# A change to a kernel

A Trainium2 kernel in raw Bass. Each change is traced through the code before it is run; then its result is given, and at the end why.

## The inputs

From the reference program:

~~~python
D_MODEL = 2048
BATCH = 1
SEQ = 256
DEPTH = 2
DEC_BATCH = 8
DEC_SEQ = 8
PAST_LEN = 2048
PAGE_SIZE = 128
N_MIXERS = 2
N_POOL_LAYERS = (DEPTH + 1) // 2
N_MLSTM_LAYERS = DEPTH // 2
POOL_WINDOWS = (2, 4, 8, 16)
N_POOL_GROUPS = len(POOL_WINDOWS)
POOL_GROUP_DIM = D_MODEL // N_POOL_GROUPS
POOL_BUF = max(POOL_WINDOWS) - 1
MLSTM_HEADS = 4
QK_DIM = D_MODEL // 2
V_DIM = D_MODEL
QK_HEAD_DIM = QK_DIM // MLSTM_HEADS
V_HEAD_DIM = V_DIM // MLSTM_HEADS
MLSTM_IN_DIM = 2 * QK_DIM + 2 * V_DIM + 2 * MLSTM_HEADS
CHUNK = 64
GATE_CAP = 15.0
D_FF = 4 * D_MODEL
EPS = 1e-6
kernel_name = "hybrid_pool_mlstm_decoder_step"
_drawn_inputs = setup_inputs
def setup_inputs(seed: int = 0) -> dict:
    key = jax.random.key(seed)
    ks = jax.random.split(key, 20)
    nrm = jax.random.normal
    f32 = jnp.float32
    b_i = 0.1 * nrm(ks[10], (N_MLSTM_LAYERS, MLSTM_HEADS), f32)
    b_f = jnp.linspace(3.0, 6.0, MLSTM_HEADS, dtype=f32)[None, :] + 0.1 * nrm(ks[11], (N_MLSTM_LAYERS, MLSTM_HEADS), f32)
    return {
        "x_prompt": nrm(ks[0], (BATCH, SEQ, D_MODEL), f32),
        "x_sample": nrm(ks[1], (DEC_BATCH, DEC_SEQ, D_MODEL), f32),
        "state_pool": nrm(ks[2], (N_POOL_LAYERS, DEC_BATCH, POOL_BUF, D_MODEL), f32),
        "state_mlstm_C": 0.05 * nrm(ks[3], (N_MLSTM_LAYERS, DEC_BATCH, MLSTM_HEADS, QK_HEAD_DIM, V_HEAD_DIM), f32),
        "state_mlstm_n": 0.1 * nrm(ks[4], (N_MLSTM_LAYERS, DEC_BATCH, MLSTM_HEADS, QK_HEAD_DIM), f32),
        "state_mlstm_m": nrm(ks[5], (N_MLSTM_LAYERS, DEC_BATCH, MLSTM_HEADS), f32),
        "norm_mix": 1.0 + 0.02 * nrm(ks[6], (DEPTH, D_MODEL), f32),
        "norm_ffn": 1.0 + 0.02 * nrm(ks[7], (DEPTH, D_MODEL), f32),
        "norm_final": 1.0 + 0.02 * nrm(ks[8], (D_MODEL,), f32),
        "pool_w": nrm(ks[9], (N_POOL_LAYERS, N_POOL_GROUPS, POOL_GROUP_DIM, POOL_GROUP_DIM), f32) * POOL_GROUP_DIM ** -0.5,
        "pool_scale": 1.0 + 0.02 * nrm(ks[12], (N_POOL_LAYERS, D_MODEL), f32),
        "mlstm_w_in": nrm(ks[13], (N_MLSTM_LAYERS, D_MODEL, MLSTM_IN_DIM), f32) * D_MODEL ** -0.5,
        "mlstm_b_gate": jnp.concatenate([b_i, b_f], axis=-1),
        "mlstm_head_norm": 1.0 + 0.02 * nrm(ks[14], (N_MLSTM_LAYERS, V_DIM), f32),
        "mlstm_w_out": nrm(ks[15], (N_MLSTM_LAYERS, V_DIM, D_MODEL), f32) * V_DIM ** -0.5,
        "ffn_w_up": nrm(ks[16], (DEPTH, D_MODEL, D_FF), f32) * D_MODEL ** -0.5,
        "ffn_w_down": nrm(ks[17], (DEPTH, D_FF, D_MODEL), f32) * D_FF ** -0.5,
    }
def setup_inputs(seed=0):
    import zlib
    import numpy as np
    out = dict(_drawn_inputs(seed))
    spreads = {}
    factors = {}
    for name, (base, spread) in spreads.items():
        noise = np.random.default_rng([zlib.crc32(name.encode()), seed]).standard_normal(out[name].shape)
        drawn = base * np.exp(spread * noise) if base else spread * noise
        out[name] = __import__('jax').numpy.asarray(drawn.astype(out[name].dtype))
    for name, factor in factors.items():
        out[name] = (out[name] * factor).astype(out[name].dtype)
    return out
~~~

## The kernel

This version passes the check below. Parts that the changes do not touch are left out, as marked.

~~~python
from contextlib import ExitStack
import numpy as np
import concourse.bass as bass
from concourse import mybir
F32 = mybir.dt.float32
F32R = mybir.dt.float32r
ACT = mybir.ActivationFunctionType
ALU = mybir.AluOpType
P = 128
D = 2048
KT = D // P
TP, NSEQ, TS = 256, 8, 8
NS = NSEQ * TS
T = TP + NS
TT = 3
ROWS = (P, P, NS)
EPS = 1e-6
RING = 4
CK = 2
NC = 512
MT = NC // P
# ... lines 22 to 25 left out
GROUPS = 4
PAD = 15
NEAR = PAD - TS
BT = P + 16
B0, B1, BS, BP = 0, BT, BT + P, BT + P + NS
B_ALL = BP + NS
# ... lines 32 to 35 left out
GP = 32
# ... lines 37 to 39 left out
V_MIX, V_FFN, V_FIN, V_SCALE, V_HEAD, V_ALL = 0, 32, 64, 80, 96, 112
# ... lines 41 to 86 left out
FILL = {f: n + 1 for n, f in enumerate(fill_list())}
ACT_FILL = {f: n + 1 for n, f in enumerate([f for f in fill_list() if f[0] in ("turn", "updp")])}
DVE_FILL = {f: n + 1 for n, f in enumerate([f for f in fill_list() if f[0] not in ("turn", "updp")])}
X3_USES = {u: n + 1 for n, u in enumerate(["den0", "den1", "ms0", "den2", "ms1", "den3", "ms2", "ms3"])}
ITEMS = [(h, b) for h in range(HEADS) for b in (0, "prompt", *range(1, NSEQ))]
C_SLOTS = 6
ITEM = {it: n for n, it in enumerate(ITEMS)}
def c_slot(h, b):
    return (ITEM[h, b] + C_SLOTS - 1) % C_SLOTS
def c_loads(h, b):
    n = ITEM[h, b]
# ... lines 98 to 105 stand in the diff
def bc(ap, shape):
    return ap.unsqueeze(1).broadcast_to(shape)
def build(nc, A, O):
    with ExitStack() as ctx:
# ... lines 110 to 114 left out
        def sem(name):
            return ctx.enter_context(nc.semaphore(name))
        hT = sb("hT", [P, KT, T])
        w_raw = sb("w_raw", [P, RING, CK, NC])
        w_hi = sb("w_hi", [P, RING, CK, NC], F32R)
        w_lo = sb("w_lo", [P, RING, CK, NC], F32R)
        ident = sb("ident", [P, P])
        one = sb("one", [P, 1])
# ... lines 123 to 134 left out
        rcol = sb("rcol", [P, 4])
# ... lines 136 to 139 left out
        with ExitStack() as r:
            yT = sb("yT", [P, KT, T], F32, r)
# ... lines 142 to 145 left out
        a_hi = sb("a_hi", [P, KT, T], F32R)
        a_lo = sb("a_lo", [P, KT, T], F32R)
        with ExitStack() as r:
            band = sb("band", [P, GROUPS, B_ALL], F32, r)
            pad4 = sb("pad4", [P, BS], F32, r)
            far = sb("far", [P, NC], F32, r)
            gain = sb("gain", [P, D], F32, r)
            junk = sb("junk", [P, D], F32, r)
# ... lines 154 to 173 left out
        with ExitStack() as r:
# ... lines 175 to 186 left out
            qs = sb("qs", [P, 2, NSEQ * GP + GP - TS], F32, r)
# ... lines 188 to 191 left out
            nsum = sb("nsum", [P, 2, 1 + NSEQ], F32, r)
            cols = sb("cols", [P, 6, HEADS], F32, r)
        negm, EW, dec_row = gate_row[:, R_NEGM:R_E], gate_row[:, R_E:R_DEC], gate_row[:, R_DEC:R_WK]
        wk_row = gate_row[:, R_WK:R_ALL]
        rd, r2b, hss = rv, sqt, acc
# ... lines 197 to 208 stand in the diff
        w_in = [sem(f"w_in{i}") for i in range(RING)]
        c_in = [sem(f"c_in{i}") for i in range(C_SLOTS)]
        c_out = [sem(f"c_out{i}") for i in range(C_SLOTS)]
        pool_out = sem("pool_out")
# ... lines 213 to 215 left out
        w_hi_ok = sem("w_hi_ok")
        w_lo_ok = sem("w_lo_ok")
        gemm = sem("gemm")
        evicted = sem("evicted")
        x_sq = sem("x_sq")
# ... lines 221 to 227 stand in the diff
        r_sum = sem("r_sum")
        r_inv = sem("r_inv")
        r_ok = sem("r_ok")
# ... lines 231 to 234 left out
        u_ok = sem("u_ok")
        d_ok = sem("d_ok")
        d_hi_ok = sem("d_hi_ok")
        d_lo_ok = sem("d_lo_ok")
# ... lines 239 to 307 left out
        def vec(n):
            return vecs[:, n:n + 1]
# ... lines 310 to 316 left out
        def query(b, t):
            at = b * GP + (GP - TS) - TS * (b // 2)
# ... lines 319 to 345 left out
        @block.sync
        def _(sp):
            def pool_load(n):
# ... lines 349 to 369 stand in the diff
            def state_load(h, b):
                n = ITEM[h, b]
                if n >= C_SLOTS:
                    sp.wait_ge(c_out[c_slot(h, b)], 16 * (c_stores(h, b) - 1))
                elif c_slot(h, b) == C_SLOTS - 1:
                    sp.wait_ge(w_lo_ok, chunk_no(S_QKV + 7, CH - 1) + 1)
                sp.dma_start(c_at[c_slot(h, b)], c_dram[b, h]).then_inc(c_in[c_slot(h, b)], 16)
            def state_store(h, b):
                if b == "prompt":
# ... lines 379 to 383 left out
            def load_o(a):
                h, c = a // CH, a % CH
                if h < HEADS:
                    sp.wait_ge(w_lo_ok, chunk_no(S_O, a) - A_RING + 1)
                    sp.dma_start(w_raw[:, o_slot(a)], w_qkvo[c][:, :, (8 + h) * NC:(9 + h) * NC]).then_inc(w_in[o_slot(a)], 16)
                else:
                    sp.wait_ge(w_lo_ok, chunk_no(S_OUT, c) - A_RING + 1)
                    sp.dma_start(w_raw[:, c], w_out[c][:, :, 0:NC]).then_inc(w_in[c], 16)
# ... lines 392 to 397 stand in the diff
                    with sp.Fori(0, MT) as j:
                        for c in range(CH):
                            load(s0 + sl * 8 + j, c, w_up[layer][c][:, :, bass.ds(sl * D + j * NC, NC)])
                    with sp.Fori(0, MT) as j:
                        for c in range(CH):
                            load(s0 + 4 + sl * 8 + j, c, w_down[layer][sl, c][:, :, bass.ds(j * NC, NC)])
            ffn(0, S_FFN0)
            with sp.Fori(0, 8) as j:
                for c in range(CH):
                    load(S_QKV + j, c, w_qkvo[c][:, :, bass.ds(j * NC, NC)])
# ... lines 408 to 426 left out
            for c in range(A_RING, CH):
                if c == RING - 1:
                    sp.wait_ge(c_out[C_SLOTS - 1], 16 * len(ITEMS) // C_SLOTS)
                    sp.dma_start(w_raw[:, c], w_out[c][:, :, 0:NC]).then_inc(w_in[c], 16)
# ... lines 431 to 436 left out
            sp.wait_ge(gemm, tile_done(S_END - MT - 1, MT - 1))
            sp.dma_start(fin_gain, A["norm_final"].rearrange("(o d) -> o d", o=1)[:, D - NC:].broadcast_to([P, NC])).then_inc(fin_in, 16)
            for n, t in enumerate(LAST_TILES):
                rows = tok(t)
                sp.wait_ge(y_done, 3 * n + 1)
                sp.dma_start(O["y_last"][rows, :], yrow[0:ROWS[t], t, D - NC:]).then_inc(y_out, 16)
                for i in range(2):
                    at = slice(FT // 2 * ROWS[t] * i, FT // 2 * ROWS[t] * (i + 1))
                    sp.wait_ge(y_done, 3 * n + 2 + i)
                    sp.dma_start(O["y_first"][:, FT * rows.start + at.start:FT * rows.start + at.stop],
                                 yrow[:, t, at]).then_inc(y_out, 16)
# ... lines 448 to 452 left out
            sp.wait_ge(y_out, 16 * 3 * TT)
        @block.gpsimd
        def _(pool):
# ... lines 456 to 469 left out
            def draw(g):
                w = 2 << g
                link(pool.memset(band[:, g, :], 1.0 / w))
                for n in range(w - 1):
                    link(pool.memset(band[:, g, n:n + 1], 1.0 / (n + 1)))
                for rows, at, n in ((slice(0, P), B0, P + 16), (slice(0, P), B1, P), (slice(0, NS), BS, NS)):
                    select(band[rows, g, at:at + n], [[1, n]], -1)
                    if w < TS or n > NS:
                        select(band[rows, g, at:at + n], [[-1, n]], 1, base=w - 1)
                same = band[0:NS, g, BS:BP].rearrange("p (b t) -> p b t", t=TS)
                select(same, [[-TS, NSEQ], [0, TS]], 1)
                if w > TS:
                    past = band[0:NS, g, BP:BP + NS].rearrange("p (b t) -> p b t", t=TS)
                    select(past, [[-TS, NSEQ], [-1, TS]], 1)
                    select(past, [[TS, NSEQ], [0, TS]], -1, base=TS - 1)
                near = band[NS:P, g, BS:BP].rearrange("p (b t) -> p b t", t=TS)
                select(near, [[-NEAR, NSEQ], [-1, TS]], 1, base=w - TS)
                if w > TS:
                    select(near, [[-NEAR, NSEQ], [0, TS]], 1)
                select(near, [[NEAR, NSEQ], [0, TS]], -1, base=NEAR - 1)
                own = band[0:NS, g, BS:BP]
                link(pool.tensor_tensor(own, own, ident[0:NS, 0:NS], ALU.subtract))
                two = band[:, g, 0:2 * BT].rearrange("p (a n) -> p a n", n=BT)[:, :, 0:P]
                pool.tensor_tensor(two, two, bc(ident[:, :], [P, 2, P]), ALU.subtract).then_inc(band_drawn, 1)
                pool.wait_ge(band_drawn, g + 1)
            def rooted(g):
                for t in range(2):
# ... lines 497 to 505 stand in the diff
            for k in range(KT):
                pool.wait_ge(sq_ok, k + 1)
                pool.tensor_tensor(acc[:, :], acc[:, :], sq0(k), ALU.add).then_inc(ssq_ok, 1)
# ... lines 509 to 512 left out
            for at in (0, NS):
                rows = slice(at, at + NS)
                select(causal_s[rows, :], [[1, NS]], -1, fill=NEG)
                select(causal_s[rows, :].rearrange("p (b t) -> p b t", t=TS), [[-TS, NSEQ], [0, TS]], 1, fill=NEG)
            link(pool.memset(parts[:, :, :], 1.0))
            for n in range(4):
                rows = slice(n * GP, (n + 1) * GP)
# ... lines 520 to 526 left out
            with nc.allow_non_contiguous_dma("a few values"):
                pool.dma_start(bgate[:, :], A["mlstm_b_gate"][0].rearrange("(g h) -> h g", h=HEADS)).then_inc(small_in, 16)
                pool.dma_start(m0[:, :], A["state_mlstm_m"][0].rearrange("b h -> h b")).then_inc(small_in, 16)
            def squares(j, base, tiles=KT):
# ... lines 531 to 533 left out
                for k in range(tiles):
                    pool.wait_ge(evicted, base + k + 1)
                    pool.tensor_tensor(sqt[:, :], hT[:, k, :], hT[:, k, :], ALU.mult).then_inc(sq_ok, 1)
# ... lines 537 to 539 left out
            pool.wait_ge(tail_ok, GROUPS)
            pool.wait_ge(u_ok, GROUPS)
# ... lines 542 to 548 left out
            def hidden_tiles(first, s, k0):
                for m in range(MT):
                    hi = a_hi[:, bass.ds(k0 + m, 1), :]
                    lo = a_lo[:, bass.ds(k0 + m, 1), :]
                    pool.wait_ge(evicted, tiles_out(s, m))
                    pool.tensor_tensor(sq[:, m % 2], relu[:, m], relu[:, m], ALU.mult).then_inc(a_sq_ok, 1)
# ... lines 555 to 561 stand in the diff
            pool.memset(gw[:, :, :].bitcast(F32), 0.0).then_inc(gw_lo_ok, 1)
            ffn(0, S_FFN0)
            pool.wait_ge(gw_hi_ok, 2)
            pool.wait_ge(gw_lo_ok, 1)
            for n, (hi, lo) in enumerate(GATE_COLS):
                pool.tensor_tensor(gw[:, :, lo:lo + HEADS], gw_raw[:, :, n * HEADS:(n + 1) * HEADS],
                                   gw[:, :, hi:hi + HEADS].bitcast(F32), ALU.subtract).then_inc(gw_lo_ok, 1)
            squares(1, MT * GROUPS + MT * (S_QKV - MT))
# ... lines 570 to 573 left out
            pool.dma_start(nT[:, :, :, :].rearrange("p h t b -> p (h t b)"), A["n_cols"]).then_inc(small_in, 16)
# ... lines 575 to 606 left out
            def rows_of(h):
# ... lines 608 to 610 left out
                pool.dma_start(gate_row[:, :], head_gates[h:h + 1, :].broadcast_to([P, R_ALL])).then_inc(rows_in, 16)
# ... lines 612 to 660 left out
        def _(act):
            shift = [0] * RING
            def split(s, c):
# ... lines 664 to 666 left out
                if isinstance(s, int) and s == S_OUT and c == RING - 1:
                    act.wait_ge(gemm, used(S_QKV + 7, CH - 1))
                else:
                    act.wait_ge(gemm, used_before(s, c))
                act.activation(w_hi[:, c % RING], w_raw[:, c % RING], ACT.Copy).then_inc(w_hi_ok, 1)
            def split_o(a):
# ... lines 673 to 675 left out
                act.wait_ge(gemm, o_used(a))
                act.activation(w_hi[:, o_slot(a)], w_raw[:, o_slot(a)], ACT.Copy).then_inc(w_hi_ok, 1)
            def split_pool(n):
                act.wait_ge(w_in[n % RING], 16 * (n // RING + 1))
                if n >= RING:
                    act.wait_ge(gemm, pool_used((n - RING) // 2, n % 2))
                act.activation(w_hi[:, n % RING], w_raw[:, n % RING], ACT.Copy).then_inc(w_hi_ok, 1)
# ... lines 683 to 706 left out
            def square(t):
                act.wait_ge(x_in[t], 16)
                if t:
                    act.wait_ge(x_sq, t)
                act.activation(junk[0:ROWS[t], 0:D // 2], xrow[0:ROWS[t], t, 0:D // 2], ACT.Square, scale=D ** -0.5,
                               accum_out=xcol[0:ROWS[t], t:t + 1]).then_inc(x_sq, 1)
            def tile_root(t):
                act.wait_ge(r0_inv, 2 * t + 2)
                r = rcol[0:ROWS[t], t:t + 1]
                act.activation(r, r, ACT.Sqrt).then_inc(r0_ok, 1)
            def op_split(j, k, scale):
# ... lines 718 to 748 stand in the diff
                if g + 1 < GROUPS:
                    for i in TURN:
                        d_hi(g + 1, i)
                for k in done:
                    if k >= SQ_RING:
                        act.wait_ge(ssq_ok, k - SQ_RING + 1)
                    act.activation(sq0(k), hT[:, k, :], ACT.Square).then_inc(sq_ok, 1)
            def hidden(s, first, k0):
                def after(m):
                    act.wait_ge(evicted, tiles_out(s, m))
                    act.activation(a_hi[:, bass.ds(k0 + m, 1), :], relu[:, m:m + 1], ACT.Square).then_inc(a_hi_ok, 1)
                return after
            def norm_op(s, j, col):
                def after(m):
                    act.wait_ge(evicted, tiles_out(s, m))
# ... lines 764 to 781 left out
            for j in range(MT):
                s = S_QKV - MT + j
                slab(s, norm_op(s, 1, V_MIX + KT))
                if j == 0:
                    act.wait_ge(small_in, 48)
                    act.wait_ge(gw_lo_ok, 1)
                    for n, (hi, lo) in enumerate(GATE_COLS):
                        act.activation(gw[:, :, hi:hi + HEADS], gw_raw[:, :, n * HEADS:(n + 1) * HEADS],
                                       ACT.Copy).then_inc(gw_hi_ok, 1)
            slab(S_QKV, None, {6: lambda: root(2, Rb[:, :], rv[:, :])})
            def gate_logs():
                act.wait_ge(gz_ok, 6)
                act.activation(grow[:, :], gz[:, 0, :], ACT.Tanh, scale=1.0 / CAP, bias=bgate[:, 0:1]).then_inc(tanh_ok, 1)
                act.activation(gz[:, 1, :], gz[:, 1, :], ACT.Tanh, scale=1.0 / CAP, bias=bgate[:, 1:2]).then_inc(act_c, 1)
                act.wait_ge(act_c, 1)
                act.activation(gz[:, 1, :], gz[:, 1, :], ACT.Exp, scale=-CAP).then_inc(tanh_ok, 1)
# ... lines 798 to 806 left out
            def prep(h, i):
                p = h % 2
                if i < TT:
# ... lines 810 to 813 left out
                    rows = slice(0, P) if i < 2 else half_of(h)
# ... lines 815 to 843 left out
            def key(h, b):
# ... lines 845 to 850 left out
                act.activation(kwb[:, b % 2, :], k3[:, g, :].bitcast(F32), ACT.Copy,
                               scale=parts[:, (2 * h + g) % 4, b % 4:b % 4 + 1]).then_inc(kwb_ok, 1)
# ... lines 853 to 924 left out
            for n, t in enumerate(LAST_TILES):
                rows, r = slice(0, ROWS[t]), rcol[0:ROWS[t], t:t + 1]
# ... lines 927 to 935 left out
        def _(v):
# ... lines 937 to 941 left out
            def lo_of(slot):
                v.tensor_tensor(w_lo[:, slot], w_raw[:, slot], w_hi[:, slot].bitcast(F32), ALU.subtract).then_inc(w_lo_ok, 1)
            def split(s, c):
                v.wait_ge(w_hi_ok, chunk_no(s, c) + 1)
                lo_of(c % RING)
            def split_o(a):
                if a >= CH * HEADS:
                    return split(S_OUT, a - CH * HEADS)
                v.wait_ge(w_hi_ok, chunk_no(S_O, a) + 1)
                lo_of(o_slot(a))
            def split_pool(n):
                v.wait_ge(w_hi_ok, n + 1)
                lo_of(n % RING)
            def slab(s, evict, mid=None, last=False):
# ... lines 956 to 970 left out
                for m in range(MT):
                    v.wait_ge(gemm, tile_done(s, m))
# ... lines 973 to 977 left out
            def half_square(t):
                v.wait_ge(x_in[t], 16)
# ... lines 980 to 984 left out
            def tile_inverse(t):
                v.wait_ge(x_sq, t + 1)
                v.wait_ge(x_sqv, t + 1)
                rows = slice(0, ROWS[t])
                r = rcol[rows, t:t + 1]
                v.scalar_tensor_tensor(out=r, in0=xcol[rows, t:t + 1], scalar=EPS, in1=scol[rows, t:t + 1], op0=ALU.add,
                                       op1=ALU.add).then_inc(r0_inv, 1)
                v.wait_ge(r0_inv, 2 * t + 1)
                v.reciprocal(r, r).then_inc(r0_inv, 1)
# ... lines 994 to 1002 stand in the diff
                if i == 0:
                    ins = v.tensor_tensor(a_lo[:, k:k + MT, TP:T], sample_part(X[0]), a_hi[:, k:k + MT, TP:T].bitcast(F32),
                                          ALU.subtract)
                ins.then_inc(d_lo_ok, 1)
            def op_split(j, k, col):
                v.wait_ge(op_hi_ok, KT * j + k + 1)
# ... lines 1009 to 1036 stand in the diff
                for m in range(MT):
                    k = MT * g + m
# ... lines 1039 to 1050 stand in the diff
                    for i in TURN:
                        d_lo(g + 1, i)
                split_pool(2 * g + 2) if g < GROUPS - 1 else split(0, 0)
            op_split(0, 1, V_FFN)
            pooled(GROUPS - 1)
# ... lines 1056 to 1058 left out
            split(0, LEAD - 1)
            for k in (4, 5):
                op_split(0, k, V_FFN)
            def op_splits(i):
# ... lines 1063 to 1072 stand in the diff
            def hidden(s, first):
                def evict(m):
                    if not (isinstance(first, int) and first == 0):
                        v.wait_ge(a_lo_ok, first + m - 3)
                        v.wait_ge(a_hi_ok, first + m - 3)
                    v.scalar_tensor_tensor(out=relu[:, m], in0=G[:, m, 0:T], scalar=0.0, in1=Rb[:, :], op0=ALU.max,
                                           op1=ALU.mult).then_inc(evicted, 1)
                return evict
            def add(k0):
                def evict(m):
                    h = hT[:, bass.ds(k0 + m, 1), :]
                    v.tensor_tensor(h, G[:, m:m + 1, 0:T], h, ALU.add).then_inc(evicted, 1)
                return evict
            def add_norm(s, j, col):
                k0 = (s % 4) * MT
                def evict(m):
                    h = hT[:, k0 + m, :]
                    v.tensor_tensor(h, G[:, m, 0:T], h, ALU.add).then_inc(evicted, 1)
# ... lines 1091 to 1129 left out
            def gate_rows():
# ... lines 1131 to 1133 left out
                for n, ends in enumerate(GATE_COLS):
                    for out, at in zip((gz, gz_low), ends):
                        rows = slice(at, at + HEADS)
# ... lines 1137 to 1323 left out
            for n, t in enumerate(LAST_TILES):
                rows, r = slice(0, ROWS[t]), rcol[0:ROWS[t], t:t + 1]
                v.wait_ge(last_done, n + 1)
                if t == 2:
                    v.wait_ge(half_ok, 1)
                    v.tensor_tensor(s_half, G[0:NS, t, :], s_half, ALU.add).then_inc(both_ok, 1)
# ... lines 1330 to 1334 left out
                v.scalar_tensor_tensor(out=yrow[rows, t, D - NC:], in0=s_half if t == 2 else G[rows, t, :], scalar=r,
                                       in1=fin_gain[rows, :], op0=ALU.mult, op1=ALU.mult).then_inc(y_done, 1)
                v.wait_ge(r_wide, n + 1)
                for i in range(2):
                    half = slice(FT // 2 * i, FT // 2 * (i + 1))
                    out = yrow[:, t, FT // 2 * ROWS[t] * i:FT // 2 * ROWS[t] * (i + 1)].rearrange("p (a r) -> p a r", r=ROWS[t])
                    v.tensor_tensor(out, yT[:, half, tok(t)], bc(X[t][:, 0:ROWS[t]], [P, FT // 2, ROWS[t]]), ALU.mult).then_inc(y_done, 1)
        @block.tensor
        def _(pe):
            def chunk(slot, hi, lo, k0, first, last, tile=None, ready=None, halfway=None, piece_at=MT // 2):
                for m in range(MT):
# ... lines 1346 to 1358 left out
                    if last:
                        ins.then_inc(gemm, 1)
                if not last:
                    ins.then_inc(gemm, 1)
            def slab(s, hi, lo, ready=None, mid=None):
                for c in range(CH):
                    pe.wait_ge(w_lo_ok, chunk_no(s, c) + 1)
                    free = (lambda m: pe.wait_ge(evicted, s * MT + (MT * (GROUPS - 1) + m + 1))) if c == 0 else None
                    chunk(c % RING, hi, lo, CK * c, c == 0, c == CH - 1, free, ready)
                    if mid:
# ... lines 1369 to 1383 stand in the diff
                    at = slice(TP + i * NS, TP + (i + 1) * NS)
                    ins = pe.matmul(X[0][:, at], xrow[0:rows, 2, features(g, i)], band[0:rows, g, BS:BP], start=False,
                                    stop=g < GROUPS - 1, skip_group_check=True)
                    if g == GROUPS - 1:
                        ins = pe.matmul(X[0][:, at], far[0:NS, i * P:(i + 1) * P], band[0:NS, g, BP:BP + NS], start=False,
# ... lines 1389 to 1429 stand in the diff
            def norm_sum(j):
                pe.wait_ge(ssq_ok, KT * j + KT)
                pe.matmul(X[3][:, 0:T], ones, acc[:, :], start=True, stop=True).then_inc(r_sum, 1)
# ... lines 1433 to 1465 left out
            def bank_free(f):
                done = order[:order.index(f)]
# ... lines 1468 to 1472 left out
            def token_gates():
# ... lines 1474 to 1476 left out
                for t in range(TT):
                    for n, row in enumerate((grow[:, tok(t)], gates[:, R_WK + t * P:R_WK + t * P + ROWS[t]])):
                        at = 4 * (2 * t + n)
                        for r in range(0, P, ROWS[t]):
                            ins = pe.matmul(X[0][r:r + ROWS[t], at:at + HEADS], row, eye, start=at == 0, stop=True,
                                            skip_group_check=True)
# ... lines 1483 to 1513 left out
            def samples_turned(h):
                pe.wait_ge(hs_kept, h + 1)
                for n in range(4):
                    ins = pe.matmul(X[2][:, n * NS:(n + 1) * NS], hs[:, n * P:(n + 1) * P], fold[:, :], start=True, stop=True,
                                    skip_group_check=True)
# ... lines 1519 to 1525 left out
            def num(h):
                bank_free(("num", h, 0))
                for n in range(4):
                    w = slice(n * P, (n + 1) * P)
                    at = (n % 2) * TP
                    pe.matmul(X[n // 2][:, at:at + TP], kvp[:, 0, w], ST[:, 0:TP], start=n % 2 == 0, stop=False,
                              skip_group_check=True)
                    ins = pe.matmul(X[n // 2][:, at + P:at + TP], kvp[:, 1, w], ST[:, TP:384], start=False, stop=True,
                                    skip_group_check=True)
# ... lines 1535 to 1554 left out
            for h in range(HEADS):
                p = h % 2
                for c in range(CH):
                    s = S_O + h
                    pe.wait_ge(w_lo_ok, chunk_no(s, c) + 1)
                    free = (lambda m: pe.wait_ge(evicted, tiles_out(s - 1, m))) if c == 0 else None
# ... lines 1561 to 1564 left out
                    if c == 0:
# ... lines 1566 to 1568 left out
                        pe.matmul(X[2][:, :], ST[half_of(h), 384:512], kvs[half_of(h), 0:DV], start=True, stop=False,
                                  skip_group_check=True)
# ... lines 1571 to 1592 left out
            def token_sums(x, first, last):
                for t in range(TT):
                    ins = pe.matmul(X[3][0:ROWS[t], t:t + 1], x[:, tok(t)], one[:, 0:1], start=first and t == 0, stop=last,
                                    skip_group_check=True)
# ... lines 1597 to 1601 left out
            def tokens(t, c, end=False):
                for i in range(CK):
                    k, at = CK * c + i, c % RING
                    first, last = c == 0 and i == 0, end and i == CK - 1
                    if t == 2:
                        pe.matmul(G[:, t, :], s_pair[:, k, :], w_hi[:, at, i, :], start=first, stop=False,
                                  skip_group_check=True)
                        ins = pe.matmul(G[:, t, :], s_pair[:, k, :], w_lo[:, at, i, :], start=False, stop=last,
                                        skip_group_check=True)
                    else:
                        pe.matmul(G[:, t, :], a_hi[:, k, tok(t)], w_hi[:, at, i, :], start=first, stop=False,
                                  skip_group_check=True)
                        pe.matmul(G[:, t, :], a_lo[:, k, tok(t)], w_hi[:, at, i, :], start=False, stop=False,
                                  skip_group_check=True)
                        ins = pe.matmul(G[:, t, :], a_hi[:, k, tok(t)], w_lo[:, at, i, :], start=False, stop=last,
                                        skip_group_check=True)
# ... lines 1618 to 1639 left out
            for n, t in enumerate(LAST_TILES):
                for c in range(CH - RING, CH):
                    if n == 0:
                        pe.wait_ge(w_lo_ok, chunk_no(s, c) + 1)
# ... lines 1644 to 1657 left out
    for at, n in ((0, P), (P, P), (TP, NS)):
# ... lines 1659 to 1665 left out
def kernel(**inputs):
# ... lines 1667 to 1669 left out
    arrays, ins, outs = {}, {}, {}
    for name in _INS:
        a = np.ascontiguousarray(inputs[name])
        arrays[f"in_{name}"] = a
        ins[name] = nc.dram_tensor(f"in_{name}", a.shape, F32, kind="ExternalInput").ap()
    x = np.concatenate([np.asarray(inputs["x_prompt"]).reshape(TP, D), np.asarray(inputs["x_sample"]).reshape(NS, D)])
    rows = [np.asarray(inputs[name]).reshape(-1, P) for name in ("norm_mix", "norm_ffn", "norm_final", "pool_scale", "mlstm_head_norm")]
    state = np.asarray(inputs["state_pool"])[0]
# ... lines 1678 to 1684 stand in the diff
        ins[name] = nc.dram_tensor(f"in_{name}", a.shape, F32, kind="ExternalInput").ap()
    for name, shape in _OUTS:
        outs[name] = nc.dram_tensor(f"out_{name}", shape, F32, kind="ExternalOutput").ap()
    build(nc, ins, outs)
    r = run_bass_kernel_spmd(nc, [arrays], core_ids=[0])
    return results(r.results[0])
~~~

## The check

Each version is built for the chip and then run in the instruction-level simulator with its race detector on. The run must end, and the outputs must be finite and agree with the reference within bounds. A version can fail by a data race, a semaphore race, a deadlock, NaN or inf, wrong values, a read of memory that it has not written, or a refusal by the build. The simulator fills memory that was never written with NaN and refuses most reads of bytes that still belong to an earlier tile.

## Change 1, to the kernel above

~~~diff
--- before.py
+++ after.py
@@ -98,8 +98,12 @@
     return sum(1 for m in range(n % C_SLOTS, n + 1, C_SLOTS) if ITEMS[m][1] != "prompt")
 def c_stores(h, b):
     return ITEM[h, b] // C_SLOTS + 1
-WARM = (13, 5, 8, 6)
+WARM = (22, 4)
+FIRST = (1, 2, 3, 0)
 TURN = (1, 0, 2, 3)
+XS = TP + NS + NSEQ * NEAR
+SPARE = 8
+Z_BANK = (0, 1, 3)
 SQ_RING = 6
 LAST_TILES = (2, 0, 1)
 FT = KT - MT
@@ -197,12 +201,26 @@
         fin_gain = yT[:, 12:14, :].rearrange("p a t -> p (a t)")[:, 0:NC]
         s_half = yT[:, 14:16, :].rearrange("p a t -> p (a t)")[0:NS, 0:NC]
         s_pair = op_lo[:, :, 0:2 * NS]
+        near = yT[:, 10, 0:MT * NSEQ * NEAR].rearrange("p (k r) -> p k r", r=NSEQ * NEAR)
+        z_rows = yT[:, 11:16, :].rearrange("p a t -> p (a t)")[:, 0:TT * NC].rearrange("p (t n) -> p t n", n=NC)
+        xs_hi, xs_lo = (x[:, SPARE:SPARE + MT + 1, :].rearrange("p a t -> p (a t)")[:, 0:MT * XS].rearrange("p (k r) -> p k r", r=XS)
+                        for x in (a_hi, a_lo))
+        gain_row = junk[0:1, :]
         c_at = [*(cst[:, i] for i in range(C_SLOTS - 1)), w_raw[:, RING - 1]]
         G = ctx.enter_context(nc.psum_tensor("G", [P, MT, 512], F32))
         X = [ctx.enter_context(nc.psum_tensor(f"X{i}", [P, 512], F32)) for i in range(4)]
         x_in = [sem(f"x_in{t}") for t in range(TT)]
         far_in = sem("far_in")
-        gain_in = [sem(f"gain_in{i}") for i in range(2)]
+        near_in = sem("near_in")
+        row_in = sem("row_in")
+        gain_wide = sem("gain_wide")
+        gain_act = sem("gain_act")
+        gain_dve = sem("gain_dve")
+        xs_hi_ok = sem("xs_hi_ok")
+        xs_lo_ok = sem("xs_lo_ok")
+        z_ok = sem("z_ok")
+        z_act = sem("z_act")
+        z_dve = sem("z_dve")
         h_in = [sem(f"h_in{g}") for g in range(GROUPS)]
         vecs_in = sem("vecs_in")
         small_in = sem("small_in")
@@ -221,7 +239,7 @@
         x_sqv = sem("x_sqv")
         old_out = sem("old_out")
         band_drawn = sem("band_drawn")
-        band0_ok = sem("band0_ok")
+        band1_ok = sem("band1_ok")
         band_ok = sem("band_ok")
         r0_inv = sem("r0_inv")
         r0_ok = sem("r0_ok")
@@ -349,21 +367,22 @@
                 sp.dma_start(w_raw[:, n % RING], w_pool[n // 2, n % 2]).then_inc(w_in[n % RING], 16)
             def residual_load(g):
                 sp.dma_start(hT[:, MT * g:MT * g + MT, :], A["x_cols"][:, MT * g:MT * g + MT, :]).then_inc(h_in[g], 16)
-            for t in range(TT):
+            def row_load(t):
                 src = A["x_prompt"][0, t * P:(t + 1) * P, :] if t < 2 else A["sample_rows"]
                 sp.dma_start(xrow[:, t, :], src).then_inc(x_in[t], 16)
-            sp.dma_start(gain[:, 0:NC], A["mix_rows"][:, 0:NC]).then_inc(gain_in[0], 16)
+            sp.dma_start(gain_row, A["norm_mix"][0:1, :]).then_inc(row_in, 16)
+            pool_load(0)
             sp.dma_start(vecs[:, :], A["vec_cols"]).then_inc(vecs_in, 16)
-            pool_load(0)
+            residual_load(0)
+            sp.dma_start(near, A["near_cols"]).then_inc(near_in, 16)
+            row_load(0)
             pool_load(1)
-            residual_load(0)
-            sp.dma_start(gain[:, NC:], A["mix_rows"][:, NC:]).then_inc(gain_in[1], 16)
+            row_load(1)
+            row_load(2)
             pool_load(2)
             pool_load(3)
             residual_load(1)
             sp.dma_start(far[0:NS, :], A["state_far"]).then_inc(far_in, 16)
-            residual_load(2)
-            residual_load(3)
             def load(s, c, src):
                 sp.wait_ge(w_lo_ok, chunk_no(s, c) - RING + 1)
                 sp.dma_start(w_raw[:, c % RING], src).then_inc(w_in[c % RING], 16)
@@ -392,6 +411,8 @@
             for n in range(RING, 2 * GROUPS):
                 sp.wait_ge(w_lo_ok, n - RING + 1)
                 pool_load(n)
+                if n % 2:
+                    residual_load(n // 2)
             sp.dma_start(O["pool_old"], A["state_pool"][0, :, TS:PAD, :]).then_inc(old_out, 16)
             def ffn(layer, s0):
                 with sp.Fori(0, SLICES) as sl:
@@ -497,9 +518,10 @@
                     at = slice((B0, B1)[t], (B1, BS)[t])
                     pool.wait_ge(r0_ok, t + 1)
                     pool.tensor_scalar(band[:, g, at], band[:, g, at], rcol[:, t:t + 1], None, ALU.mult).then_inc(band_ok, 1)
-                    pool.wait_ge(band_ok, 2 * (g - 1) + t + 1)
+                    pool.wait_ge(band_ok, 2 * (g - 2) + t + 1)
             draw(0)
-            for g in range(1, GROUPS):
+            draw(1)
+            for g in range(2, GROUPS):
                 draw(g)
                 rooted(g)
             link(pool.memset(acc[:, :], 0.0))
@@ -555,7 +577,7 @@
                     pool.wait_ge(a_sq_ok, first + m + 1)
                     pool.wait_ge(a_hi_ok, first + m + 1)
                     pool.tensor_tensor(lo, sq[:, m % 2:m % 2 + 1], hi.bitcast(F32), ALU.subtract).then_inc(a_lo_ok, 1)
-            pool.wait_ge(d_lo_ok, KT)
+            pool.wait_ge(d_lo_ok, KT - MT)
             pool.wait_ge(pool_out, 16 * 2)
             with nc.allow_non_contiguous_dma("8 columns"):
                 pool.dma_start(gw_raw[:, :, :], w_gate).then_inc(small_in, 16)
@@ -718,31 +740,51 @@
                 act.activation(op_hi[:, k, :], hT[:, k, :], ACT.Copy, scale=scale).then_inc(op_hi_ok, 1)
             def d_hi(g, i):
                 k = MT * g + i
-                n = (1, 2, 3, 0).index(i) if g == 0 else TURN.index(i)
-                act.wait_ge(d_ok, MT * g + n + 1)
+                n = (TURN if g > 1 else FIRST).index(i)
+                act.wait_ge(d_ok, MT * (g - 1) + n + 1)
                 ins = act.activation(a_hi[:, k, 0:TP], X[i][:, 0:TP], ACT.Copy, scale=vec(V_MIX + k))
                 if i == 0:
                     ins = act.activation(a_hi[:, k:k + MT, TP:T], sample_part(X[0]), ACT.Copy)
                 ins.then_inc(d_hi_ok, 1)
+            def xs_split(k):
+                act.activation(xs_hi[:, k, 0:T], hT[:, k, :], ACT.Copy, scale=vec(V_MIX + k)).then_inc(xs_hi_ok, 1)
+            def z_out(t):
+                rows = slice(0, XS - TP if t == 2 else P)
+                act.wait_ge(z_ok, t + 1)
+                act.wait_ge(r0_ok, t + 1)
+                act.activation(z_rows[rows, t, :], G[rows, Z_BANK[t], :], ACT.Copy, scale=rcol[rows, t:t + 1]).then_inc(z_act, 1)
+            for n in range(2):
+                act.wait_ge(gain_wide, n + 1)
+                act.activation(gain[:, n * NC:(n + 1) * NC], X[n][:, :], ACT.Copy).then_inc(gain_act, 1)
+            split_pool(0)
+            act.wait_ge(vecs_in, 16)
+            act.wait_ge(h_in[0], 16)
+            xs_split(0)
+            xs_split(1)
+            act.wait_ge(near_in, 16)
+            act.activation(xs_hi[:, :, T:], near, ACT.Copy).then_inc(xs_hi_ok, 1)
+            xs_split(2)
+            xs_split(3)
             square(0)
+            split_pool(1)
             tile_root(0)
             square(1)
             tile_root(1)
             square(2)
-            act.wait_ge(vecs_in, 16)
-            d_hi(0, 1)
+            z_out(0)
             tile_root(2)
-            split_pool(0)
-            for i in TURN[1:]:
-                d_hi(0, i)
-            split_pool(1)
-            for g in range(GROUPS + 1):
+            z_out(2)
+            split_pool(2)
+            for i in FIRST:
+                d_hi(1, i)
+            split_pool(3)
+            for g in range(1, GROUPS + 1):
                 if g < GROUPS:
                     for n in (2 * g + 2, 2 * g + 3):
                         split_pool(n) if n < 8 else split(0, n - 8)
                 else:
                     split(0, LEAD - 1)
-                done = range(MT * (g - 1), MT * g) if g else ()
+                done = range(MT * (g - 1), MT * g)
                 for k in done:
                     act.wait_ge(evicted, k + 1)
                     op_split(0, k, vec(V_FFN + k))
@@ -994,9 +1036,13 @@
             def rooted(t):
                 at = slice((B0, B1)[t], (B1, BS)[t])
                 v.wait_ge(r0_ok, t + 1)
-                v.tensor_scalar(band[:, 0, at], band[:, 0, at], rcol[:, t:t + 1], None, ALU.mult).then_inc(band0_ok, 1)
+                v.tensor_scalar(band[:, 1, at], band[:, 1, at], rcol[:, t:t + 1], None, ALU.mult).then_inc(band1_ok, 1)
+            def xs_split(k):
+                v.wait_ge(xs_hi_ok, (1, 2, 4, 5)[k])
+                v.scalar_tensor_tensor(out=xs_lo[:, k, 0:T], in0=hT[:, k, :], scalar=vec(V_MIX + k),
+                                       in1=xs_hi[:, k, 0:T].bitcast(F32), op0=ALU.mult, op1=ALU.subtract).then_inc(xs_lo_ok, 1)
             def d_lo(g, i):
-                k, n = MT * g + i, MT * g + TURN.index(i)
+                k, n = MT * g + i, MT * (g - 1) + (TURN if g > 1 else FIRST).index(i)
                 v.wait_ge(d_hi_ok, n + 1)
                 ins = v.scalar_tensor_tensor(out=a_lo[:, k, 0:TP], in0=X[i][:, 0:TP], scalar=vec(V_MIX + k),
                                              in1=a_hi[:, k, 0:TP].bitcast(F32), op0=ALU.mult, op1=ALU.subtract)
@@ -1009,28 +1055,38 @@
                 v.scalar_tensor_tensor(out=op_lo[:, k, :], in0=hT[:, k, :], scalar=vec(col + k),
                                        in1=op_hi[:, k, :].bitcast(F32), op0=ALU.mult, op1=ALU.subtract).then_inc(op_lo_ok, 1)
             v.wait_ge(consts, 1)
+            for n in range(2, 4):
+                v.wait_ge(gain_wide, n + 1)
+                v.tensor_copy(gain[:, n * NC:(n + 1) * NC], X[n][:, :]).then_inc(gain_dve, 1)
+            v.wait_ge(vecs_in, 16)
+            v.wait_ge(h_in[0], 16)
+            xs_split(0)
+            xs_split(1)
+            v.wait_ge(xs_hi_ok, 3)
+            v.tensor_tensor(xs_lo[:, :, T:], near, xs_hi[:, :, T:].bitcast(F32), ALU.subtract).then_inc(xs_lo_ok, 1)
+            split_pool(0)
+            xs_split(2)
+            xs_split(3)
             half_square(0)
             tile_inverse(0)
-            v.wait_ge(band_drawn, 1)
-            rooted(0)
+            split_pool(1)
             half_square(1)
             tile_inverse(1)
-            rooted(1)
             half_square(2)
             tile_inverse(2)
+            v.wait_ge(band_drawn, 2)
+            rooted(0)
+            rooted(1)
+            v.wait_ge(z_ok, 2)
+            v.tensor_scalar(z_rows[:, 1, :], G[:, Z_BANK[1], :], rcol[:, 1:2], None, ALU.mult).then_inc(z_dve, 1)
             def samples(g):
                 cols = slice(g * NC, (g + 1) * NC)
                 x = xrow[0:NS, 2, cols]
-                v.wait_ge(gain_in[1 if g else 0], 16)
+                v.wait_ge(gain_act, 2)
+                v.wait_ge(gain_dve, 2)
                 v.scalar_tensor_tensor(out=x, in0=x, scalar=rcol[0:NS, 2:3], in1=gain[0:NS, cols], op0=ALU.mult,
                                        op1=ALU.mult).then_inc(u_ok, 1)
             v.wait_ge(r0_ok, 3)
-            samples(0)
-            v.wait_ge(vecs_in, 16)
-            d_lo(0, 1)
-            split_pool(0)
-            for i in TURN[1:]:
-                d_lo(0, i)
             samples(1)
             def pooled(g):
                 v.wait_ge(h_in[g], 16)
@@ -1039,12 +1095,18 @@
                     v.wait_ge(gemm, pool_tile(g, m))
                     v.scalar_tensor_tensor(out=hT[:, k, :], in0=G[:, m, 0:T], scalar=vec(V_SCALE + k), in1=hT[:, k, :],
                                            op0=ALU.mult, op1=ALU.add).then_inc(evicted, 1)
-            for g in range(GROUPS):
-                if g:
+            for i in FIRST[:-1]:
+                d_lo(1, i)
+            split_pool(2)
+            pooled(0)
+            d_lo(1, 0)
+            samples(2)
+            for g in range(1, GROUPS):
+                if g > 1:
                     pooled(g - 1)
                 split_pool(2 * g + 1)
-                if g < 2:
-                    samples(g + 2)
+                if g == 1:
+                    samples(3)
                 if g == 2:
                     op_split(0, 0, V_FFN)
                 if g + 1 < GROUPS:
@@ -1063,10 +1125,12 @@
                 def two():
                     for k in (6 + 2 * i, 7 + 2 * i):
                         op_split(0, k, V_FFN)
+                    if i == 0:
+                        samples(0)
                     if i:
                         cols = slice((i - 1) * NC, i * NC)
                         x = xrow[P - GP:P, 1, cols]
-                        v.wait_ge(d_ok, KT)
+                        v.wait_ge(d_ok, KT - MT)
                         v.scalar_tensor_tensor(out=x, in0=x, scalar=rcol[P - GP:P, 1:2], in1=gain[P - GP:P, cols], op0=ALU.mult,
                                                op1=ALU.mult).then_inc(tail_ok, 1)
                 return two
@@ -1369,15 +1433,50 @@
                         mid(c)
             def keep_warm(n):
                 for _ in range(n):
-                    pe.matmul(G[:, 0, 0:P], ident[:, :], ident[:, :], start=True, stop=True)
+                    pe.matmul(G[:, 2, 0:P], ident[:, :], ident[:, :], start=True, stop=True)
             pe.wait_ge(consts, 1)
             keep_warm(9)
+            pe.wait_ge(row_in, 16)
+            for n in range(4):
+                pe.matmul(X[n][:, :], one[0:1, 0:1].broadcast_to([1, P]), gain_row[:, n * NC:(n + 1) * NC], start=True,
+                          stop=True).then_inc(gain_wide, 1)
+            keep_warm(WARM[0])
+            def features_first(c):
+                pe.wait_ge(w_hi_ok, c + 1)
+                for n, (w, x) in enumerate(((w_hi, xs_hi), (w_hi, xs_lo), (w_lo, xs_hi))):
+                    if n == 2:
+                        pe.wait_ge(w_lo_ok, c + 1)
+                    for i in range(CK):
+                        k = CK * c + i
+                        if n < 2:
+                            pe.wait_ge(xs_lo_ok if n else xs_hi_ok, (1, 2, 4, 5)[k])
+                        for t in range(TT):
+                            if t == 2 and n < 2 and c == 0:
+                                pe.wait_ge(xs_lo_ok if n else xs_hi_ok, 3)
+                            at = slice(t * P, t * P + P if t < 2 else XS)
+                            ins = pe.matmul(G[0:at.stop - at.start, Z_BANK[t], :], x[:, k, at], w[:, c, i, :], start=n == k == 0,
+                                            stop=n == 2 and k == MT - 1)
+                            if n == 2 and k == MT - 1:
+                                ins.then_inc(z_ok, 1)
+                if c == 0:
+                    ins.then_inc(gemm, 1)
+            for c in range(2):
+                features_first(c)
+            keep_warm(WARM[1])
             def features(g, i):
                 return slice((MT * g + i) * P, (MT * g + i + 1) * P)
             def prompt(g, i, t):
                 at, b = ((slice(0, BT), B0), (slice(P, TP), B1))[t]
                 return pe.matmul(X[i][:, at], xrow[:, t, features(g, i)], band[:, g, b:b + at.stop - at.start], start=t == 0,
                                  stop=t == 1, skip_group_check=True)
+            def pooled_prompt(m):
+                w = slice(m * P, (m + 1) * P)
+                pe.matmul(G[:, m, 0:BT], z_rows[:, 0, w], band[:, 0, B0:B0 + BT], start=True, stop=False, skip_group_check=True)
+                pe.matmul(G[:, m, P:TP], z_rows[:, 1, w], band[:, 0, B1:B1 + P], start=False, stop=True, skip_group_check=True)
+            def pooled_samples(m):
+                rows = slice(0, NS + NSEQ * NEAR)
+                pe.matmul(G[:, m, TP:T], z_rows[rows, 2, m * P:(m + 1) * P], band[rows, 0, BS:BP], start=False, stop=True,
+                          skip_group_check=True).then_inc(gemm, 1)
             def samples(g):
                 rows = NS + NSEQ * NEAR
                 for i in range(MT):
@@ -1389,41 +1488,45 @@
                                         stop=True, skip_group_check=True)
                 ins.then_inc(d_ok, 1)
             def differences(g):
-                pe.wait_ge(band_ok, 2 * g)
-                pe.wait_ge(u_ok, g + 1)
+                pe.wait_ge(band_ok, 2 * (g - 1))
+                pe.wait_ge(u_ok, g)
                 if g == GROUPS - 1:
                     pe.wait_ge(far_in, 16)
                 for n, i in enumerate(TURN):
-                    pe.wait_ge(d_lo_ok, MT * (g - 1) + n + 1)
+                    pe.wait_ge(d_lo_ok, MT * (g - 2) + (n + 1 if g > 2 else MT))
                     prompt(g, i, 0)
                     ins = prompt(g, i, 1)
                     if i:
                         ins.then_inc(d_ok, 1)
                     else:
                         samples(g)
-            keep_warm(WARM[0])
-            pe.wait_ge(x_in[0], 16)
-            pe.wait_ge(band0_ok, 1)
-            for i in range(MT):
-                prompt(0, i, 0)
-            keep_warm(WARM[1])
-            pe.wait_ge(x_in[1], 16)
-            pe.wait_ge(band0_ok, 2)
-            for i in (1, 2, 3, 0):
-                ins = prompt(0, i, 1)
+            pe.wait_ge(band_drawn, 1)
+            pe.wait_ge(z_act, 1)
+            pe.wait_ge(z_dve, 1)
+            for m in range(MT - 1):
+                pooled_prompt(m)
+            for t in range(TT):
+                pe.wait_ge(x_in[t], 16)
+            pe.wait_ge(gain_act, 2)
+            pe.wait_ge(gain_dve, 2)
+            pe.wait_ge(band1_ok, 2)
+            for i in FIRST:
+                prompt(1, i, 0)
+                ins = prompt(1, i, 1)
                 if i:
                     ins.then_inc(d_ok, 1)
-            keep_warm(WARM[2])
-            pe.wait_ge(x_in[2], 16)
+            pe.wait_ge(z_act, 2)
+            pooled_prompt(MT - 1)
+            for m in range(MT):
+                pooled_samples(m)
             pe.wait_ge(u_ok, 1)
-            samples(0)
-            keep_warm(WARM[3])
-            for g in range(GROUPS):
+            samples(1)
+            for g in range(1, GROUPS):
                 for c in range(2):
                     n = 2 * g + c
-                    pe.wait_ge(d_lo_ok, MT * g + (4 if c else 2))
+                    pe.wait_ge(d_lo_ok, MT * (g - 1) + (2 if g > 1 and c == 0 else 4))
                     pe.wait_ge(w_lo_ok, n + 1)
-                    free = (lambda m: pe.wait_ge(evicted, MT * (g - 1) + m + 1)) if g and c == 0 else None
+                    free = (lambda m: pe.wait_ge(evicted, MT * (g - 1) + m + 1)) if c == 0 else None
                     chunk(n % RING, a_hi, a_lo, 4 * g + CK * c, c == 0, c == 1, free)
                     if c == 0 and g + 1 < GROUPS:
                         differences(g + 1)
@@ -1678,7 +1781,7 @@
     n_cols = np.zeros((P, HEADS, 2, 1 + NSEQ), np.float32)
     n_cols[:, :, :, 1:] = np.asarray(inputs["state_mlstm_n"])[0].reshape(NSEQ, HEADS, 2, P).transpose(3, 1, 2, 0)
     for name, a in (("x_cols", x.reshape(T, KT, P).transpose(2, 1, 0)), ("vec_cols", np.concatenate(rows).T),
-                    ("mix_rows", np.broadcast_to(np.asarray(inputs["norm_mix"])[0:1], (P, D))),
+                    ("near_cols", state[:, TS:, 0:NC].reshape(NSEQ * NEAR, MT, P).transpose(2, 1, 0)),
                     ("sample_rows", np.concatenate([x[TP:], state[:, TS:].reshape(NSEQ * NEAR, D), np.zeros((TS, D), np.float32)])),
                     ("n_cols", n_cols.reshape(P, -1)), ("state_far", state[:, 0:TS, D - NC:].reshape(NS, NC))):
         arrays[f"in_{name}"] = np.ascontiguousarray(a)
~~~

### Trace

1. Hunks in order.
- Constants: WARM, FIRST, XS = 256+64+56 = 376, SPARE, Z_BANK = (0,1,3).
- Views: `near` (yT slab 10), `z_rows` (yT 11..15), `xs_hi`/`xs_lo` (a_hi/a_lo from slab 8), `gain_row` (junk row 0).
- Semaphores: ten added, `gain_in` removed, `band0_ok` becomes `band1_ok`.
- SP loads are reordered, and residuals 2 and 3 move behind pool loads 5 and 7.
- Pool: bands 0 and 1 are left unscaled there, `band_ok` restarts at g=2, and the `d_lo_ok` wait is now 12.
- ACT: gain copies, xs splits, `z_out`, and group loops from 1.
- DVE: gain copies, xs_lo, band 1 scaling, z tile 1, `samples` order 1,2,3,0.
- PE: gain broadcast, `features_first`, `pooled_prompt`, `pooled_samples`, and new waits.
- Host: `near_cols` replaces `mix_rows`.

2. Gain. One matmul per X bank has K=1, M=128, N=512, so one full bank. The stationary is a step-0 view of `one`, after `consts`, and both operands are fp32 in SBUF. ACT copies X[0], X[1] after `gain_wide` 1, 2; DVE copies X[2], X[3] after 3, 4. Does overwriting junk race with the PE read of `gain_row`? ACT's `square` writes columns 0:1024, read by matmuls 0 and 1, which its own waits cover. DVE has waited for 4, so all four reads are finished before its `half_square`. X is next written by `prompt(1, ...)` after `gain_act` 2 and `gain_dve` 2. Closed.

3. Views. MT*XS = 1504 elements fit in 5*320 = 1600. They cover slabs 8..12. `d_hi(1)` writes slabs 4..7. `d_hi(2)` writes 8..11 only after `d_ok` 5, posted by a PE matmul after `features_first`; matmuls complete in program order. `d_hi(3)` reaches slab 12 later still. `near` needs 224 of 320. `z_rows` needs 1536 of 1600. What shares yT's bytes stands in omitted lines and cannot be judged.

4. xs counts. ACT posts k0→1, k1→2, near→3, k2→4, k3→5; the tuple `(1, 2, 4, 5)[k]` agrees. DVE posts `xs_lo_ok` in the same order. For c=0, t=2 the PE waits for 3 before reading the near columns; for c=1 it already needs 4. DVE reads `near` without `near_in`, but `v.wait_ge(xs_hi_ok, 3)` follows ACT's wait on it. Host `near_cols` is [P,4,56], which matches the view; row order b*7+j matches the band rows 64..119.

5. `features_first`. Start is `n == k == 0`, so once per bank 0, 1, 3. The three groups sit in different banks, so no clear crosses them. M is 128, 128, 120 with N=512. Last products at c=1, n=2, k=3 post `z_ok` 1, 2, 3. For c=0 the final matmul has k=1, so it carries only `gemm` 1. Four `pooled_samples` bring `gemm` to 5, the usual one plus MT.
Does slot 0 get overwritten early? `split_pool(4)` needs the group-0 chunk-0 count, posted after its last w_lo product. Slot 1 follows the tile counts, later than chunk 1's reads.

6. G banks. `keep_warm` uses bank 2, outside Z_BANK. ACT reads banks 0 and 3, DVE bank 1. `pooled_prompt(0..2)` begins after `z_act` 1 and `z_dve` 1, while ACT may still read bank 3. Bank 3 is written only after `z_act` 2. Start on columns 0:144 clears the bank's bits; 128:256 then adds on 128:144 and overwrites the rest; 256:320 overwrites. This matches the PSUM page of the Trainium skill on per-column bits. DVE's `pooled(0)` reads bank m after that bank's `gemm` tile, while PE is on a later bank.

7. Algebra. Band mixes tokens and W mixes features, so the order may be exchanged. Prompt rows are scaled by `rcol` in z, and band 0 stays unscaled. The near rows must be unscaled state, yet `z_out(2)` runs `rows = slice(0, XS - TP ...)`, 0:120, with `scale=rcol[rows, 2:3]`. `tile_inverse(2)` writes only rows 0:64. Who writes rcol[64:120, 2]? It needs 1.0. The Pool prologue before `consts` (456 to 469) is left out. The preceding version makes DVE wait for `consts` immediately before `half_square` and `tile_inverse`, although those printed operations need no drawn constant, which is consistent with a Pool fill of a DVE column tensor such as rcol. No printed line shows the fill or its value. This remains open, not a finding.

8. ACT/DVE/PE cycle test. PE chunk 0 needs `w_hi_ok` 1 (ACT, after gain) and `w_lo_ok` 1 (DVE, after near). Chunk 1 needs `w_hi_ok` 2, after `square(0)`, and `w_lo_ok` 2, after `tile_inverse(0)`, which needs from ACT only x_sq 1. ACT's `z_out(0)` needs `z_ok` 1, already reachable. `tile_root(2)` needs `r0_inv` 6, posted by DVE before any z wait. DVE's `rooted` needs `band_drawn` 2, and Pool draws 0 and 1 without waiting for roots. PE then has `band1_ok` 2, and `u_ok` 1 from `samples(1)`. DVE `d_lo(1,1..3)` needs `d_hi_ok` 1..3, reached without group-1 samples. No cycle.

9. Group 1. `d_ok` posts i=1,2,3 then 0, matching FIRST in both `d_hi` and `d_lo`. DVE runs `pooled(0)` before `d_lo(1, 0)`, and all four `gemm` tiles precede `samples(1)` on PE, so that is reachable. PE chunk 2 waits `d_lo_ok` 4, `w_lo_ok` 3 and `evicted` m+1. `differences(2)` waits `band_ok` 2, `u_ok` 2, `d_lo_ok` 4, so every X bank is drained.

10. Later groups. Group 2 waits `d_lo_ok` 6, TURN's i=1 and 0, exactly k=8, 9; its second chunk needs 8. `differences(3)` steps through 5..8, with `band_ok` 4 and `u_ok` 3. Totals are 12 for `d_ok` and `d_lo_ok`, agreeing with both `KT - MT` waits. Splits are ACT 0..3, then 4,5 / 6,7 / 8,9; DVE 0,1,2 then 3,4 / 5,6 / 7 and `split(0, 0)`. Complete and in order.

11. SP. Loads 4..7 need `w_lo_ok` 1..4. Load 7 needs `split_pool(3)`, which comes after `pooled(0)` and waits for no later residual. Residual 2 follows load 5, needed by `pooled(2)` at g=3. No cycle.

12. Moved `samples(0)`. It posts `u_ok` 4; Pool's `u_ok` 4 wait covers the xrow output. PE no longer reads group 0 of xrow, and the group-0 squares precede `r0_ok` 3. The tail rows wait for `d_ok` 12, after the last prompt read.

13. Weighing. Orders, counts, banks and PSUM flags close on printed lines. The riskiest new access is rcol[64:120, 2] in `z_out(2)`. If unfilled, `z_out(2)` would read memory that the kernel has not written, on every schedule. Its fill is unseen, and the `consts` wait is only indirect support. No printed line proves a failure, so the forecast is a pass with that reservation.

Verdict before the run: it passes the check (chance of passing: 66 in 100).

### Result

The version passed the check. It also gave the right result on a Trainium2 chip.

## Why change 1 passed

A near version deadlocked:

~~~text
DeadlockException: Deadlock detected!
simulate(): machine quiescent with 17 timeline(s) still parked — deadlock:
  core 0 I-1141: parked on SemWait { wait: SyncWait { sync_type: semaphore, id: 158, ant_name: Some("tail_ok"), wait_mode: sem_ge_imm, wait_value: Some(4), wait_reg: None }, receive_overhead_ns: 8 }
  core 0 I-13490: parked on SemWait { wait: SyncWait { sync_type: semaphore, id: 141, ant_name: Some("w_lo_ok"), wait_mode: sem_ge_reg, wait_value: None, wait_reg: Some("SP_tmp_104") }, receive_overhead_ns: 0 }
[cut]
~~~

From that version to this one:

~~~diff
--- before.py
+++ after.py
@@ -578,5 +578,5 @@
                     pool.wait_ge(a_hi_ok, first + m + 1)
                     pool.tensor_tensor(lo, sq[:, m % 2:m % 2 + 1], hi.bitcast(F32), ALU.subtract).then_inc(a_lo_ok, 1)
-            pool.wait_ge(d_lo_ok, KT)
+            pool.wait_ge(d_lo_ok, KT - MT)
             pool.wait_ge(pool_out, 16 * 2)
             with nc.allow_non_contiguous_dma("8 columns"):
@@ -1131,5 +1131,5 @@
                         cols = slice((i - 1) * NC, i * NC)
                         x = xrow[P - GP:P, 1, cols]
-                        v.wait_ge(d_ok, KT)
+                        v.wait_ge(d_ok, KT - MT)
                         v.scalar_tensor_tensor(out=x, in0=x, scalar=rcol[P - GP:P, 1:2], in1=gain[P - GP:P, cols], op0=ALU.mult,
                                                op1=ALU.mult).then_inc(tail_ok, 1)
~~~

The change moves group 0 off the difference path. Differences are now formed only for groups 1 to 3 (group 1 inline, groups 2 and 3 through `differences(g + 1)`), and `d_hi`/`d_lo` number their work from `MT * (g - 1)`. Each group posts `d_ok` four times and `d_lo_ok` four times, so both end at 12, which is `KT - MT`. The easiest place to break was a wait that still expected 16.

The passing version uses `v.wait_ge(d_ok, KT - MT)` before the in-place scaling of the tail rows of `xrow`, and `pool.wait_ge(d_lo_ok, KT - MT)` before the gate-weight load. The last `d_ok` comes after group 3's last prompt matmul, so 12 still covers every PE read of those rows.

The near version kept `KT` in both. Its DVE wait could never be met, so no `tail_ok` was posted. The message shows a wait for `tail_ok` at 4 parked, which is Pool's `pool.wait_ge(tail_ok, GROUPS)`. The parked `w_lo_ok` wait through an SP register is likely the weight stream starved by the stopped DVE; the message does not name the DVE wait. Pool's own `d_lo_ok` wait comes later in its program and was not reached, but 16 would have hung it too (not run).

The rule comes from the code: a wait's value must not exceed the sum of the increments that can precede it.

The trace in hindsight. The forecast was right. Step 10 decided it: it recounted `d_ok` and `d_lo_ok` at 12 each and matched both `KT - MT` waits. Step 12 adds that 12 still follows the last prompt read. Step 7 rested on left-out lines: whether `rcol[64:120, 2]` holds 1.0 when `z_out(2)` scales the near rows. The pass and the right result on the chip settle that those rows carry a usable factor, though the line that fills them is not printed. Step 3 left open what shares the bytes of `yT`; the simulator's pass and the right chip result show no fault there in those runs.

To carry over. When a change drops one group from a counted pipeline, recount each semaphore's final total and compare it with every remaining wait, including those in distant blocks of other engines; then check that the lowered value still follows the last read it guards.
